# A change to a kernel

A Trainium2 kernel in raw Bass. Each change is traced through the code before it is run; then its result is given, and at the end why.

## The inputs

From the reference program:

~~~python
D_MODEL = 2048
BATCH = 1
SEQ = 512
DEPTH = 2
HEAD_DIM = 64
WA_HEADS = 12
WA_KV_HEADS = 4
WA_WIDTH = WA_HEADS * HEAD_DIM
WA_KV_WIDTH = WA_KV_HEADS * HEAD_DIM
WINDOW = 128
WA_BLOCK = 128
T5_BUCKETS = 32
T5_MAX_DIST = 128
ML_HEADS = 4
ML_HEAD_DIM = 128
ML_WIDTH = ML_HEADS * ML_HEAD_DIM
ML_CHUNK = 64
NA_HEADS = 12
NA_WIDTH = NA_HEADS * HEAD_DIM
GRID_W = 64
NA_KH_MAX = 8
NA_KW = 16
MIX_WIDTH = WA_WIDTH + ML_WIDTH + NA_WIDTH
IN_SIZES = (
    WA_WIDTH, WA_KV_WIDTH, WA_KV_WIDTH, WA_WIDTH,
    ML_WIDTH, ML_WIDTH, ML_WIDTH, ML_WIDTH, ML_WIDTH, 4 * ML_HEADS,
    NA_WIDTH, NA_WIDTH, NA_WIDTH, NA_WIDTH,
)
IN_WIDTH = sum(IN_SIZES)
DEEPNORM_ALPHA = (2 * DEPTH) ** 0.25
DEEPNORM_BETA = (8 * DEPTH) ** -0.25
LN_EPS = 1e-5
kernel_name = "hybrid_bidir_wgqa_mlstm_natten_deepnorm"
_drawn_inputs = setup_inputs
def setup_inputs(seed: int = 0) -> dict:
    key = jax.random.key(seed)
    ks = jax.random.split(key, 14)
    nrm = jax.random.normal
    f32 = jnp.float32
    x = nrm(ks[0], (BATCH, SEQ, D_MODEL), f32)
    emb_ln_g = 1.0 + 0.02 * nrm(ks[1], (D_MODEL,), f32)
    emb_ln_b = 0.02 * nrm(ks[2], (D_MODEL,), f32)
    w_in = nrm(ks[3], (DEPTH, D_MODEL, IN_WIDTH), f32) * (D_MODEL ** -0.5)
    b_in = 0.02 * nrm(ks[4], (DEPTH, IN_WIDTH), f32)
    w_out = nrm(ks[5], (DEPTH, MIX_WIDTH, D_MODEL), f32) * (MIX_WIDTH ** -0.5) * DEEPNORM_BETA
    b_out = 0.02 * nrm(ks[6], (DEPTH, D_MODEL), f32)
    ln_g = 1.0 + 0.02 * nrm(ks[7], (DEPTH, D_MODEL), f32)
    ln_b = 0.02 * nrm(ks[8], (DEPTH, D_MODEL), f32)
    t5_bias = 0.1 * nrm(ks[9], (T5_BUCKETS, WA_HEADS), f32)
    sink = 0.5 * nrm(ks[10], (DEPTH, WA_HEADS), f32)
    ml_f_bias = (jnp.linspace(3.0, 6.0, ML_HEADS, dtype=f32)[None, None, :]
                 + 0.1 * nrm(ks[11], (DEPTH, 2, ML_HEADS), f32))
    ml_norm_g = 1.0 + 0.02 * nrm(ks[12], (DEPTH, ML_WIDTH), f32)
    na_rpb = 0.1 * nrm(ks[13], (DEPTH, NA_HEADS, 2 * NA_KH_MAX - 1, 2 * NA_KW - 1), f32)
    return {"x": x, "emb_ln_g": emb_ln_g, "emb_ln_b": emb_ln_b, "w_in": w_in, "b_in": b_in,
            "w_out": w_out, "b_out": b_out, "ln_g": ln_g, "ln_b": ln_b, "t5_bias": t5_bias,
            "sink": sink, "ml_f_bias": ml_f_bias, "ml_norm_g": ml_norm_g, "na_rpb": na_rpb}
def setup_inputs(seed=0):
    import zlib
    import numpy as np
    out = dict(_drawn_inputs(seed))
    spreads = {}
    factors = {'t5_bias': 26.338, 'sink': 47.319, 'ml_norm_g': 8.0, 'na_rpb': 8.0}
    for name, (base, spread) in spreads.items():
        noise = np.random.default_rng([zlib.crc32(name.encode()), seed]).standard_normal(out[name].shape)
        drawn = base * np.exp(spread * noise) if base else spread * noise
        out[name] = __import__('jax').numpy.asarray(drawn.astype(out[name].dtype))
    for name, factor in factors.items():
        out[name] = (out[name] * factor).astype(out[name].dtype)
    return out
~~~

## The kernel

This version passes the check below. Parts that the changes do not touch are left out, as marked.

~~~python
import math
from contextlib import ExitStack
import numpy as np
import concourse.bass as bass
from concourse import mybir
F32 = mybir.dt.float32
F32R = mybir.dt.float32r
ACT = mybir.ActivationFunctionType
ALU = mybir.AluOpType
P = 128
S = 512
D = 2048
DEPTH = 2
KC = D // P
# ... lines 15 to 18 left out
T_PROJ = 62
T_OUT = 16
T_ALL = T_PROJ + T_OUT
HALVES = 2 * T_ALL
EVACS = T_PROJ - 1
T_NA = 6
T_WA = T_NA + 24
T_ML = T_WA + 20
SLOTS = 12
PAIRS = 12
# ... lines 29 to 36 left out
WA_SCALE = 64 ** -0.5
ML_SCALE = 128 ** -0.5
# ... lines 39 to 44 stand in the diff
    return [-(-(i + 1) * SLOTS // (2 * n)) - 1 for i in range(2 * n)]
def wa_blocks(j):
    return list(range(max(j - 1, 0), min(j + 1, NTOK - 1) + 1))
def build(nc, x, wts, bcol, bout, lng, lnb, lngt, lnbt, t5, sink, fbias, mlg, rpb, c_ident, c_onehot, c_line,
          c_namask, c_diag, out, wline, nrm, grow):
    ctx = ExitStack()
    with ctx:
        def sb(name, shape, dt=F32):
            return ctx.enter_context(nc.sbuf_tensor(name, shape, dt))
        def sem(name):
            return ctx.enter_context(nc.semaphore(name))
# ... lines 56 to 71 left out
        on = work[:, 4608:5120]
        stage = work[:, 5120:5632]
# ... lines 74 to 76 left out
        kh = sb("kh", [P, 2, S], F32R)
        kl = sb("kl", [P, 2, S], F32R)
        vt = sb("vt", [P, 4 * NAW])
        vn = sb("vn", [P, 8 * P])
        vn1 = vn[:, 0:4 * (P + 1)].rearrange("p (j d) -> p j d", j=4)
# ... lines 82 to 89 left out
        bc = sb("bc", [P, T_PROJ])
        bneg = sb("bneg", [P, T_PROJ])
# ... lines 92 to 127 left out
        hi_ready = sem("hi_ready")
        lo_ready = sem("lo_ready")
# ... lines 130 to 136 stand in the diff
        s_done = sem("s_done")
        tr = sem("tr")
# ... lines 139 to 202 left out
        def bt_total(L, pair):
            if isinstance(pair, tuple):
                return L * BT_LAYER + pair[0] * BT_NA + BT_NA
            return L * BT_LAYER + 6 * BT_NA + (pair - 6) * 16 + 16
        def k_cols(t, j, na):
            if na:
# ... lines 209 to 212 left out
        def unit_keys(j, na):
            return NAW if na else len(wa_blocks(j)) * P
        block = ctx.enter_context(nc.Block())
        @block.sync
        def _(sp):
            def weight(L, t, first=False):
                row = sp.snap((L * T_ALL + t) * P) if not isinstance(t, int) or not isinstance(L, int) else (L * T_ALL + t) * P
                if not first:
                    sp.wait_ge(lo_ready, L * HALVES + (t - 2) * 2 + 2)
                return row
            def load_weight(L, t, slot, first=False):
                row = weight(L, t, first)
                sp.dma_start(raw[slot][:, :], wts[bass.ds(row, P), :]).then_inc(raw_in[slot], 16)
# ... lines 226 to 237 left out
            def load_wa_bias(L, s, b):
                base = sp.snap((s * 6 + b * 2) * 512)
                free = sp.to_reg(L * PAIRS + s * 3 + (7 + b))
                sp.wait_ge(line_st, 16)
                sp.wait_ge(bt_free, free)
                sp.dma_start(toep[:, 0:2 * WAW].rearrange("p (h w) -> p h w", h=2),
                             bass.AP(wline.tensor, offset=base, ap=[[1, P], [512, 2], [1, WAW]])).then_inc(bt_in, 16)
            def load_gates(L, h):
                src = [grow[32 * d + h:32 * d + h + 1, :] if isinstance(h, int) else grow[bass.ds(sp.snap(h + 32 * d), 1), :]
                       for d in range(2)]
                in_dram, free = sp.to_reg(L * 16 + 16), sp.to_reg(L * 4 + h + 1)
                sp.wait_ge(g_st, in_dram)
                sp.wait_ge(gb_free, free)
# ... lines 251 to 261 left out
            load_weight(0, 0, 0, first=True)
            load_weight(0, 1, 1, first=True)
# ... lines 264 to 268 left out
            with sp.Fori(0, DEPTH) as L:
# ... lines 270 to 276 left out
                for t in range(2, 4):
                    load_weight(L, t, t % 2)
# ... lines 279 to 282 left out
                for t in range(4, 6):
                    load_weight(L, t, t % 2)
                sp.wait_ge(g_rows, L + 1)
                sp.dma_start(grow, gF[0:64, :]).then_inc(g_st, 16)
                with sp.Fori(0, 6) as p:
                    load_na_bias(L, p)
                    for i in range(4):
# ... lines 290 to 299 stand in the diff
                    for i in range(4):
                        load_weight(L, h * 4 + (T_ML + i), i % 2)
                load_gates(L, 3)
                t = T_PROJ
                for j in range(NTOK):
                    for _ in range(3 if j == 0 else 1):
                        load_weight(L, t, t % 2)
# ... lines 307 to 314 left out
                with sp.Fori(3, 9) as i:
                    for a in range(2):
                        load_weight(L, i * 2 + (T_PROJ + a), a)
# ... lines 318 to 330 left out
        def _(pool):
# ... lines 332 to 334 left out
            def split_low(g, slot, halves=(0, 1)):
                for h in halves:
                    i = slot * 2 + h
                    pool.wait_ge(hi_ready, g * 2 + (h + 1))
                    pool.tensor_tensor(wlo[i][:, :], raw[slot][:, h * 1024:(h + 1) * 1024],
                                       whi[i][:, :].bitcast(F32), ALU.subtract).then_inc(lo_ready, 1)
            def x_low(L):
                for kc in XL_POOL:
                    i = kc // 4
                    if kc == 14:
                        split_low(L * T_ALL + 2, 0, (0,))
# ... lines 346 to 350 left out
                    pool.tensor_tensor(xl[:, kc, :], xt[kc % 4], xh[:, kc, :].bitcast(F32), ALU.subtract).then_inc(xl_p, 1)
            split_low(0, 0)
            split_low(1, 1)
            with pool.Fori(0, DEPTH) as L:
                x_low(L)
                split_low(L * T_ALL + 2, 0, (1,))
                split_low(L * T_ALL + 3, 1)
                with pool.Fori(2, T_ALL // 2 + 1) as i:
                    for a in range(2):
                        split_low(L * T_ALL + i * 2 + a, a)
            pool.wait_ge(vec_in, 16 * (3 * DEPTH + 2))
            for j in range(NTOK):
                r = rows[:, j, FIN:D]
# ... lines 364 to 368 left out
        def _(pe):
            def half(L, t, par, h, bank):
                i = par * 2 + h
                w_h = whi[i][:, :].rearrange("p (k c) -> p k c", c=P)
                w_l = wlo[i][:, :].rearrange("p (k c) -> p k c", c=P)
                for k in range(8):
                    kc = h * 8 + k
                    for n, (w, v) in enumerate(((w_h, xh), (w_h, xl), (w_l, xh))):
                        first = kc == 0 and n == 0
                        last = kc == KC - 1 and n == 2
                        if k == 0 and n == 0:
                            if first and bank is not None:
                                pe.wait_ge(evac, bank)
                            pe.wait_ge(lo_ready, L * HALVES + t * 2 + (h + 1))
                        mm = pe.matmul(bP[par][:, :], w[:, k, :], v[:, kc, :], start=first, stop=last)
# ... lines 384 to 394 stand in the diff
                        for _ in range(n):
                            next(gen)
                    yield run
                next(gen, None)
            def v_transposes(na, first=bM):
                for n in range(8 if na else 4):
# ... lines 401 to 409 stand in the diff
                    if u >= 2:
                        pe.wait_ge(tr, u0 + (u - 1))
                    W = unit_keys(j, na)
                    q = qs[:, hh, j * P:(j + 1) * P]
                    pe.matmul(bS[u % 2][:, 0:W], q, k_cols(kh[:, g, :], j, na), start=True, stop=False)
                    pe.matmul(bS[u % 2][:, 0:W], q, k_cols(kl[:, g, :], j, na), start=False, stop=True).then_inc(s_done, 1)
                def turn(u):
                    pe.wait_ge(ex, u0 + (u + 1))
                    n = unit_keys(u % 4, na) // P
# ... lines 419 to 421 left out
                def values(u):
                    hh, j = u // 4, u % 4
                    pe.wait_ge(ptc, u0 + (u + 1))
                    n = unit_keys(j, na) // P
                    for i in range(n):
                        if na:
# ... lines 428 to 430 left out
                        mm = pe.matmul(bO[:, j * P + 64 * hh:j * P + 64 * hh + 64], probT[u % 2][:, i * P:(i + 1) * P],
                                       vn[:, vi * P + c:vi * P + c + 64], start=(i == 0), stop=(i == n - 1))
                    mm.then_inc(pv, 1)
                for k in range(SLOTS):
                    next(feed)()
                    if k == 0:
                        pe.wait_ge(evac, ev)
# ... lines 438 to 444 stand in the diff
                        turn(k - 1)
                    if 2 <= k <= UNITS + 1:
                        if k == 2 and vidx is not None:
                            pe.wait_ge(vn_ready, vidx + 1)
                        values(k - 2)
                for fin in feed:
                    fin()
                pe.wait_ge(on_ready, L * 16 + pair + 1)
# ... lines 453 to 455 left out
            def ml_body(L, h, feed, ev, last=False):
                for k in range(SLOTS):
# ... lines 458 to 467 stand in the diff
                        for n, (w, f) in enumerate(((kh, 0), (kl, 0), (kh, 1), (kl, 1))):
                            mm = pe.matmul(bS[0][:, :], w[:, f, k * P:(k + 1) * P], qs[:, f, :], start=(n == 0), stop=(n == 3))
                        mm.then_inc(ml_s, 1)
                    if k == 0 and last:
                        next(feed)()
                    if 4 <= k <= 7:
                        j = k - 4
                        if j == 0:
                            pe.wait_ge(ml_w, L * 16 + h * 4 + 4)
                            pe.wait_ge(vn_ready, L * 12 + h + 9)
                        for i in range(j + 1):
                            o0 = sum(512 - P * a for a in range(i)) + (j - i) * P
                            pe.matmul(ml_out(j, 0), wf[:, o0:o0 + P], vn1[:, i, :], start=(i == 0), stop=(i == j))
                        for i in range(j, 4):
                            o0 = sum(P * (a + 1) for a in range(i)) + j * P
                            mm = pe.matmul(ml_out(j, 1), wb[:, o0:o0 + P], vn1[:, i, :], start=(i == j), stop=(i == 3))
                        mm.then_inc(ml_pv, 1)
                        if j == 0:
                            pe.wait_ge(ml_sg, L * 4 + h + 1)
                            for i in range(4):
                                mm = pe.transpose(bS[0][:, i * P:(i + 1) * P], sgt[:, i * P:(i + 1) * P], ident[:, :])
                            mm.then_inc(ml_sgt, 1)
                for fin in feed:
                    fin()
                pe.wait_ge(on_ready, L * 16 + h + (Y_ML + 1))
                for j in range(4):
                    mm = pe.transpose(bS[0][:, j * P:(j + 1) * P], on[:, j * P:(j + 1) * P], ident[:, :])
                mm.then_inc(on_tr, 1)
            def out_tile(L, nb, kq):
                for h in range(2):
# ... lines 498 to 500 left out
                    for j in range(NTOK):
                        for k in range(2):
                            kc = kq * 4 + h * 2 + k
                            for n, (w, v) in enumerate(((w_h, xh), (w_h, xl), (w_l, xh))):
                                if j == 0 and k == 0 and n == 0:
                                    pe.wait_ge(lo_ready, L * HALVES + (2 * (T_PROJ + nb * 4 + kq) + h + 1))
# ... lines 507 to 516 left out
                                yield
                if kq == 3:
                    pe.drain().then_inc(w_used, 1)
            def out_feeder(L):
                def steps():
                    for kq in range(3):
                        yield from out_tile(L, 0, kq)
                gen, total = steps(), 48 * 2 * 3 // 2
                for k in range(SLOTS):
                    def run(n=(k + 1) * total // SLOTS - k * total // SLOTS):
                        for _ in range(n):
                            next(gen)
                    yield run
# ... lines 530 to 541 left out
            with pe.Fori(0, DEPTH) as L:
                for kc in range(4):
                    x_turn(L, kc)
                for h in range(2):
# ... lines 546 to 548 left out
                    for k in range(8):
# ... lines 550 to 554 left out
                        for n, (w, v) in enumerate(((w_h, xh), (w_h, xl), (w_l, xh))):
# ... lines 556 to 563 left out
                for t in range(2, 6):
                    for h in range(2):
                        for _ in half(L, t, t % 2, h, L * EVACS + (t - 2) if t > 3 else None):
                            pass
                    if t == 4:
# ... lines 569 to 571 left out
                        for n, src in enumerate((gI, gT)):
# ... lines 573 to 576 left out
                need = pe.to_reg(L + 1)
                pe.wait_ge(line_sb, 1)
# ... lines 579 to 590 stand in the diff
                    ml_body(L, h, feeder(L, [h * 4 + (T_ML + i) for i in range(4)]), L * EVACS + h * 4 + (T_ML - 1))
                ml_body(L, 3, out_feeder(L), L * EVACS + (T_ML + 12 - 1), last=True)
# ... lines 593 to 599 left out
        def _(act):
            def split_high(L, t, par, h, first=False):
                if h == 0:
                    act.wait_ge(raw_in[par], L * (8 * T_ALL) + (t - par) * 8 + 16)
# ... lines 604 to 610 stand in the diff
                if kind == "v":
                    act.activation(vt[:, 0:S], src, ACT.Identity, bias=bc[:, col]).then_inc(evac, 1)
                elif kind == "vn":
                    for i in range(2):
                        win = bass.AP(src.tensor, offset=src.offset + NA_START[2 * i],
                                      ap=[list(src.ap[0]), [8, 2], [64, 8], [1, 32]])
                        mm = act.activation(vt[:, i * 512:(i + 1) * 512].rearrange("p (w r c) -> p w r c", w=2, r=8),
                                            win, ACT.Identity, bias=bc[:, col])
                    mm.then_inc(evac, 1)
                elif kind == "o":
                    act.activation(sg[:, bass.ds(oi, 1), :].rearrange("p a s -> p (a s)"), src, ACT.Exp,
                                   bias=bneg[:, col], scale=-1.0)
# ... lines 623 to 630 stand in the diff
                                       bias=bc[:, col])
                    else:
                        dst = kh if kind == "k" else qs
                        for out_, p0, p1 in ((stage, 0, P), (dst[:, 0, :], 0, 64), (dst[:, 1, :], 64, P)):
                            o_, i_ = out_[p0:p1, :], src[p0:p1, :]
                            if kind == "qn":
                                o_ = o_.rearrange("p (j r c) -> p r j c", j=4, r=8)
                                i_ = i_.rearrange("p (r j c) -> p r j c", r=8, j=4)
# ... lines 639 to 655 stand in the diff
                        act.wait_ge(pt_done, u0 + (u + 1))
                        if u >= 2:
                            act.wait_ge(pv, u0 + (u - 1))
                        act.activation(probT[u % 2][:, 0:W], bT[u % 2][:, 0:W], ACT.Copy).then_inc(ptc, 1)
                    if k < UNITS:
                        u = k
                        W = unit_keys(u % 4, na)
                        act.wait_ge(tr, u0 + (u + 1))
                        act.activation(prob[u % 2][:, 0:W], prob[u % 2][:, 0:W], ACT.Exp, bias=mneg[:, u:u + 1],
                                       scale=-1.0, accum_out=den[:, u:u + 1]).then_inc(ex, 1)
                    if k == UNITS and not na:
                        act.wait_ge(sk_in, L * 6 + pair - 5)
                        act.activation(esk[:, :], tsk[:, :], ACT.Exp).then_inc(sk_ex, 1)
# ... lines 669 to 671 left out
                act.wait_ge(v_ln, n)
                act.activation(r0[:, :], lnv[:, :], ACT.Exp, scale=-0.5).then_inc(v_rs, 1)
# ... lines 674 to 681 stand in the diff
                        for i in Y_SLOTS.get(k, ()):
                            y_high(L, i)
                    feed_slot(k, L, tiles)
                    if k < 4:
                        i = k
                        if i == 0:
                            act.wait_ge(gb_in, L * 128 + h * 32 + 32)
                            act.wait_ge(gd_ready, L * 4 + h + 1)
                        of = sum(512 - P * a for a in range(i))
                        ob = sum(P * (a + 1) for a in range(i))
                        act.activation(wf[:, of:of + P], gdiag[0][:, i * P:(i + 1) * P], ACT.Exp, bias=ah[:, 0, i:i + 1])
                        if i < 3:
                            act.activation(wf[:, of + P:of + 512 - P * i], gbc[0][:, (i + 1) * P:512], ACT.Exp, bias=ah[:, 0, i:i + 1])
                        if i:
                            act.activation(wb[:, ob:ob + P * i], gbc[1][:, 0:P * i], ACT.Exp, bias=ah[:, 1, i:i + 1])
                        act.activation(wb[:, ob + P * i:ob + P * (i + 1)], gdiag[1][:, i * P:(i + 1) * P], ACT.Exp,
                                       bias=ah[:, 1, i:i + 1]).then_inc(ml_e, 1)
                    if k == 9:
                        rsqrt(L * 5 + h + 2)
            def layer_norm(L):
# ... lines 702 to 706 left out
                normalise(0)
                for kc in range(KC):
# ... lines 709 to 715 stand in the diff
                        col = bass.ds(L * KC + kc, 1)
                        act.activation(xt[3], out_set[1][3][:, :], ACT.Identity, bias=lbt[:, col],
# ... lines 718 to 721 left out
                    act.activation(xh[:, kc, :], xt[kc % 4], ACT.Copy).then_inc(xh_ready, 1)
            act.preload_act_table_set("natural_log_exp_and_others")
            for t in range(2):
                for h in range(2):
                    split_high(0, t, t, h, first=True)
            act.wait_ge(c_in, N_CONST)
            with act.Fori(0, DEPTH) as L:
                layer_norm(L)
                split_high(L, 2, 0, 1)
                act.wait_ge(l_ready, L + 1)
                act.activation(graw, bM[:, :], ACT.Identity, bias=bc[:, 0:1])
                act.drain().then_inc(g_in, 1)
# ... lines 734 to 741 stand in the diff
                        cols = bM[:, :].rearrange("p (n j d x) -> p n j d x", n=2, j=4, d=2)[:, :, :, :, 0:4]
                        act.activation(acol[:, :].rearrange("p (j d h) -> p j d h", j=4, d=2), cols[:, 0], ACT.Copy)
                        act.activation(emcol[:, :].rearrange("p (j d h) -> p j d h", j=4, d=2), cols[:, 1], ACT.Exp)
                        act.drain().then_inc(g_col, 1)
                    split_high(L, t + 2, t % 2, 0)
# ... lines 747 to 787 stand in the diff
                split_high(L, T_PROJ + 5, 1, 1)
                with act.Fori(3, 9) as i:
                    for a in range(2):
                        for h in range(2):
                            split_high(L, i * 2 + (T_PROJ + a), a, h)
# ... lines 793 to 798 left out
        def _(dve):
            def silu(n, yi):
                dve.wait_ge(st_in, n)
                dve.tensor_scalar(stage, stage, 1e38, 1.0, ALU.min, ALU.add)
                dve.drain()
                dve.reciprocal(stage, stage)
# ... lines 805 to 828 stand in the diff
                dve.tensor_scalar(s_, s_, 1e38, 1.0, ALU.min, ALU.add)
                dve.drain()
                dve.reciprocal(s_, s_)
            def na_bias(hh):
                tab = toep[:, hh * 8 * NAT:(hh + 1) * 8 * NAT].rearrange("p (r w) -> p r w", r=8)
                for m, dl in enumerate(NA_DELTA):
# ... lines 835 to 839 left out
            def pair_body(L, pair, na, posts, vidx, b=0):
                u0 = dve.snap(L * (PAIRS * UNITS) + pair * UNITS)
                for k in range(SLOTS):
                    if k == 0:
                        if na:
                            dve.wait_ge(bt_in, bt_total(L, (pair,)))
                            na_bias(0)
                            dve.drain()
                        else:
                            dve.wait_ge(bt_in, L * BT_LAYER + pair * 16 + (6 * BT_NA - 6 * 16 + 16))
                            dve.tensor_copy(bias[:, 0:768], toep[:, 0:768])
                            col = dve.snap(pair * 2 - 12)
                            dve.tensor_scalar(nsk[:, :], snk[:, bass.ds(col, 2)], -1.0, None, ALU.mult)
                            dve.drain().then_inc(bt_free, 1)
                    if k == 1 and vidx is not None:
                        dve.wait_ge(vtr, vidx + 1)
                        dve.tensor_copy(vn[:, 0:512], bM[:, :])
                        if na:
                            dve.tensor_copy(vn[:, 512:1024], bO[:, :])
                        dve.drain().then_inc(vn_ready, 1)
                    if k == 2 and na:
                        na_bias(1)
                        dve.drain().then_inc(bt_free, 1)
                    if k < UNITS:
                        u, hh, j = k, k // 4, k % 4
                        W = unit_keys(j, na)
                        if na:
                            c0 = hh * 768 + NA_TABLE[j] * NAW
                            hi_, lo_ = c0 + NAW - 1, c0 - 1
                        else:
                            first = wa_blocks(j)[0] - (j - 1)
                            hi_ = hh * WAW + WAW - 1 - first * P
                            lo_ = hi_ - W
                        bslice = bias[:, hi_:(lo_ if lo_ >= 0 else None):-1]
                        start = 3e38 if na else nsk[:, hh:hh + 1]
# ... lines 875 to 880 left out
                    for f in posts.get(k, ()):
                        f()
                    if k == UNITS and not na:
                        dve.drain()
                        dve.tensor_tensor(tsk[:, :].rearrange("p (h j) -> p h j", h=2),
                                          mneg[:, :].rearrange("p (h j) -> p h j", h=2),
                                          nsk[:, :].unsqueeze(2).broadcast_to([P, 2, 4]), ALU.subtract)
                        dve.drain().then_inc(sk_in, 1)
                    if k == UNITS + 1:
                        dve.wait_ge(ex, u0 + UNITS)
                        if not na:
                            dve.wait_ge(sk_ex, L * 6 + pair - 5)
# ... lines 893 to 903 left out
                dve.wait_ge(on_tr, L * 16 + pair + 1)
                y = zy[:, bass.ds(pair, 1), :].rearrange("p a s -> p (a s)")
                if na:
# ... lines 907 to 913 left out
                for f in posts.get(SLOTS, ()):
# ... lines 915 to 925 left out
            def y_low(L, i):
                dve.wait_ge(yh_ready, L * 16 + (i + 1))
                dve.tensor_tensor(xl[:, i, :], zy[:, i, :], xh[:, i, :].bitcast(F32), ALU.subtract).then_inc(yl_ready, 1)
            def ml_body(L, h, posts, last=False):
                for k in range(SLOTS):
                    if last:
                        for i in Y_SLOTS.get(k, ()):
# ... lines 933 to 952 left out
                    if k < 4:
# ... lines 954 to 961 left out
                        dve.scalar_tensor_tensor(out=wb[:, ob:ob + P * (i + 1)], in0=s_[:, 0:P * (i + 1)], scalar=ML_SCALE,
                                                 in1=wb[:, ob:ob + P * (i + 1)], op0=ALU.mult, op1=ALU.mult)
# ... lines 964 to 971 stand in the diff
                    dve.tensor_copy(dn[:, 3 * b:3 * b + n],
# ... lines 973 to 995 left out
                    dve.bn_aggr(mv[:, j, :], stats[:, j * 6:j * 6 + 6])
# ... lines 997 to 1002 stand in the diff
                                      ALU.subtract, ALU.mult)
# ... lines 1004 to 1008 left out
                for f in posts.get(SLOTS, ()):
# ... lines 1010 to 1022 left out
            def layer_norm(L):
                norm_scale(L)
                def normalise(c):
                    for j in range(3):
                        r = rows[:, j, c * 512:(c + 1) * 512]
                        last = dve.tensor_scalar(r, r, mv[:, j, 0:1], rstd[:, j:j + 1], ALU.subtract, ALU.mult)
                    last.then_inc(ln_d, 1)
# ... lines 1030 to 1034 left out
                def low(kc):
                    dve.wait_ge(xt_d, L * 12 + (3 * (kc // 4) + kc % 4 + 1))
                    dve.wait_ge(xh_ready, L * 16 + (kc + 1))
                    dve.tensor_tensor(xl[:, kc, :], xt[kc % 4], xh[:, kc, :].bitcast(F32), ALU.subtract).then_inc(xl_d, 1)
# ... lines 1039 to 1059 left out
            with dve.Fori(0, DEPTH) as L:
# ... lines 1061 to 1076 left out
                dve.scalar_tensor_tensor(out=gF[0:64, :], in0=gF[0:64, :], scalar=0.0, in1=gT[0:64, :], op0=ALU.min, op1=ALU.subtract)
# ... lines 1078 to 1082 left out
                dve.tensor_tensor(gI[0:64, :], gI[0:64, :], graw[0:64, :], ALU.subtract)
# ... lines 1084 to 1087 left out
                dve.tensor_scalar(gF[0:64, :], gF[0:64, :], -1.0, None, ALU.mult)
                dve.drain()
                dve.tensor_tensor(gT[0:64, :], gF[0:64, :], graw[0:64, :], ALU.subtract)
                dve.drain().then_inc(g_rows, 1)
                silu(L * STAGED + 1, 0)
                split_k(L * STAGED + 2)
                split_q(L * STAGED + 3)
                def posts(st, yi):
                    return {6: [lambda: silu(st + 1, yi)], 9: [lambda: split_k(st + 2)], SLOTS: [lambda: split_q(st + 3)]}
                with dve.Fori(0, 6) as p:
# ... lines 1098 to 1109 stand in the diff
                ml_body(L, 3, {}, last=True)
# ... lines 1111 to 1131 left out
            for j in range(NTOK):
                r = rows[:, j, 0:FIN]
                dve.scalar_tensor_tensor(out=r, in0=r, scalar=mv[:, j, 0:1], in1=cb[1][:, 0:FIN], op0=ALU.subtract, op1=ALU.mult)
# ... lines 1135 to 1138 left out
(WA_Q, WA_K, WA_V, WA_Z, ML_Q, ML_K, ML_V, ML_O, ML_Z, ML_IF, NA_Q, NA_K, NA_V, NA_Z) = (
    np.concatenate([[0], np.cumsum(SIZES)[:-1]]).tolist())
def tile_columns():
    cols = [None, None]
    def step(v, z, k, q, i):
        return [v + P * i, z + P * i, k + P * i, q + P * i]
    for i in range(6):
        cols += step(NA_V, NA_Z, NA_K, NA_Q, i)
# ... lines 1147 to 1154 stand in the diff
        cols += step(ML_V, ML_Z, ML_K, ML_Q, h)
    assert len(cols) == T_PROJ
    return cols
def kernel(x, emb_ln_g, emb_ln_b, w_in, b_in, w_out, b_out, ln_g, ln_b, t5_bias, sink, ml_f_bias,
           ml_norm_g, na_rpb):
    import concourse.bacc as bacc
    from concourse.bass_utils import run_bass_kernel_spmd
    f = np.float32
    cols = tile_columns()
    n_tiles = DEPTH * T_ALL + 2
    wts = np.zeros((n_tiles, P, D), f)
    bcol = np.zeros((DEPTH, P, T_PROJ), f)
    gate_rows = [32 * g + h for g in range(4) for h in range(4)]
    y_rows = np.concatenate([np.arange(1280, 2048), np.arange(0, 768), np.arange(768, 1280)])
    for l in range(DEPTH):
        wk = w_in[l].reshape(KC, P, -1)
        for t, c in enumerate(cols):
            tile = wts[l * T_ALL + t].reshape(P, KC, P)
            if c is not None:
# ... lines 1174 to 1179 left out
        wts[l * T_ALL + T_PROJ:(l + 1) * T_ALL] = wo.transpose(3, 0, 2, 1, 4).reshape(T_OUT, P, D)
# ... lines 1181 to 1191 left out
    for m, (q0, k0) in enumerate(((0, 0), (16, 8), (48, 32))):
# ... lines 1193 to 1200 left out
    arrays = dict(
        x=x.reshape(S, D), wts=wts.reshape(n_tiles * P, D), bcol=bcol.reshape(DEPTH * P, T_PROJ), bout=b_out,
# ... lines 1203 to 1209 left out
    args = {k: nc.dram_tensor(f"in_{k}", v.shape, F32, kind="ExternalInput").ap() for k, v in arrays.items()}
    out = nc.dram_tensor("out_0", (S, D), F32, kind="ExternalOutput").ap()
    wline = nc.dram_tensor("window_lines", (12, 512), F32, kind="Internal").ap()
    nrm = nc.dram_tensor("normalised_rows", (S, D), F32, kind="Internal").ap()
    grow = nc.dram_tensor("gate_rows", (64, S), F32, kind="Internal").ap()
# ... lines 1215 to 1217 left out
~~~

## The check

Each version is built for the chip and then run in the instruction-level simulator with its race detector on. The run must end, and the outputs must be finite and agree with the reference within bounds. A version can fail by a data race, a semaphore race, a deadlock, NaN or inf, wrong values, a read of memory that it has not written, or a refusal by the build. The simulator fills memory that was never written with NaN and refuses most reads of bytes that still belong to an earlier tile.

## Change 1, to the kernel above

~~~diff
--- before.py
+++ after.py
@@ -39,6 +39,8 @@
 XL_DVE = (0, 4, 8, 9, 12, 13)
 XL_POOL = tuple(kc for kc in range(KC) if kc not in XL_DVE)
 ST_NA, ST_WA, ST_ML, STAGED = 3, 21, 35, 44
+ZQ_NA, ZQ_WA, ZQ_ML, ZQ = 2, 14, 26, 32
+K_NA, K_WA, K_ML, KS = 1, 7, 9, 12
 Y_SLOTS = {0: (0, 1), 1: (2, 3), 2: (4, 5), 3: (6, 7), 4: (8,), 5: (9, 10), 6: (11, 12), 7: (13, 14)}
 Y_WA, Y_ML = 6, 12
 def half_slots(n):
@@ -130,7 +132,9 @@
         w_used = sem("w_used")
         evac = sem("evac")
         st_in = sem("st_in")
-        st_out = sem("st_out")
+        zq_out = sem("zq_out")
+        k_low = sem("k_low")
+        k_out = sem("k_out")
         o_in = sem("o_in")
         bt_in = sem("bt_in")
         bt_free = sem("bt_free")
@@ -290,10 +294,10 @@
                         load_weight(L, p * 4 + (T_NA + i), i % 2)
                 with sp.Fori(0, 2) as s:
                     t = T_WA
-                    for b, n in enumerate((4, 2, 4)):
+                    for b, n in enumerate((3, 3, 4)):
                         load_wa_bias(L, s, b)
                         for i in range(n):
-                            load_weight(L, s * 10 + t, i % 2)
+                            load_weight(L, s * 10 + t, t % 2)
                             t += 1
                 with sp.Fori(0, 3) as h:
                     load_gates(L, h)
@@ -384,11 +388,11 @@
                         if k == 7 and n == 2:
                             mm.then_inc(w_used, 1)
                         yield
-            def feeder(L, tiles):
+            def feeder(L, tiles, par=0):
                 def steps():
                     for i, t in enumerate(tiles):
                         for h in range(2):
-                            yield from half(L, t, i % 2, h, L * EVACS + (t - 2))
+                            yield from half(L, t, (i + par) % 2, h, L * EVACS + (t - 2))
                 gen, total = steps(), 48 * len(tiles)
                 for k in range(SLOTS):
                     def run(n=(k + 1) * total // SLOTS - k * total // SLOTS):
@@ -401,9 +405,9 @@
                     bank = first if n < 4 else bO
                     mm = pe.transpose(bank[:, (n % 4) * P:(n % 4 + 1) * P], vt[:, n * P:(n + 1) * P], ident[:, :])
                 mm.then_inc(vtr, 1)
-            def pair_body(L, pair, tiles, na, ev, staged, b=0, vidx=None):
+            def pair_body(L, pair, tiles, na, ev, zq, ks, b=0, vidx=None):
                 u0 = pe.snap(L * (PAIRS * UNITS) + pair * UNITS)
-                feed = feeder(L, tiles)
+                feed = feeder(L, tiles, b % 2)
                 def scores(u):
                     hh, j = u // 4, u % 4
                     g = hh if na else (2 * b + hh) // 3
@@ -438,7 +442,8 @@
                         if vidx is not None:
                             pe.wait_ge(gated, L * 16 + pair)
                             v_transposes(na)
-                        pe.wait_ge(st_out, staged)
+                        pe.wait_ge(k_out, ks)
+                        pe.wait_ge(zq_out, zq)
                     if k < UNITS:
                         scores(k)
                     if 1 <= k <= UNITS:
@@ -458,10 +463,11 @@
                     if k or not last:
                         next(feed)()
                     if k == 0:
-                        pe.wait_ge(evac, ev)
+                        pe.wait_ge(evac, ev - 3)
                         pe.wait_ge(gated, L * 16 + h + Y_ML)
                         v_transposes(False, bT[0])
-                        pe.wait_ge(st_out, L * STAGED + h * 3 + ST_ML)
+                        pe.wait_ge(k_out, L * KS + h + K_ML)
+                        pe.wait_ge(zq_out, L * ZQ + h * 2 + ZQ_ML)
                     if k < 4:
                         if k:
                             pe.wait_ge(ml_w, L * 16 + h * 4 + k)
@@ -579,12 +585,12 @@
                 pe.wait_ge(g_col, need)
                 with pe.Fori(0, 6) as p:
                     pair_body(L, p, [p * 4 + (T_NA + i) for i in range(4)], True,
-                              L * EVACS + p * 4 + 5, L * STAGED + p * 3 + ST_NA, vidx=L * 12 + p)
+                              L * EVACS + p * 4 + 5, L * ZQ + p * 2 + ZQ_NA, L * KS + p + K_NA, vidx=L * 12 + p)
                 with pe.Fori(0, 2) as s:
                     t = T_WA
-                    for b, n in enumerate((4, 2, 4)):
+                    for b, n in enumerate((3, 3, 4)):
                         pair_body(L, s * 3 + (6 + b), [s * 10 + (t + i) for i in range(n)], False,
-                                  L * EVACS + s * 10 + (t - 1), L * STAGED + s * 7 + (ST_WA + 2 * b), b=b,
+                                  L * EVACS + s * 10 + (t - 1), L * ZQ + s * 6 + (ZQ_WA + 2 * b), L * KS + s + K_WA, b=b,
                                   vidx=(L * 12 + s + 6) if b == 0 else None)
                         t += n
                 with pe.Fori(0, 3) as h:
@@ -604,7 +610,7 @@
                 if not first:
                     act.wait_ge(w_used, L * HALVES + (t - 2) * 2 + (h + 1))
                 act.activation(whi[par * 2 + h][:, :], raw[par][:, h * 1024:(h + 1) * 1024], ACT.Copy).then_inc(hi_ready, 1)
-            def take(L, t, par, kind, yi=None, oi=None, st=None):
+            def take(L, t, par, kind, yi=None, oi=None, free=None):
                 act.wait_ge(w_used, L * HALVES + t * 2 + 2)
                 src = bP[par][:, :]
                 col = bass.ds(t, 1)
@@ -623,8 +629,8 @@
                     act.drain().then_inc(o_in, 1)
                     act.sem_inc(evac, 1)
                 else:
-                    if st is not None:
-                        act.wait_ge(st_out, st)
+                    if free is not None:
+                        act.wait_ge(*free)
                     if kind == "z":
                         act.activation(stage, src, ACT.Exp, bias=bneg[:, col], scale=-1.0)
                         act.activation(zy[:, bass.ds(yi, 1), :].rearrange("p a s -> p (a s)"), src, ACT.Identity,
@@ -639,17 +645,28 @@
                             act.activation(o_, i_, ACT.Identity, bias=bc[p0:p1, col])
                     act.drain().then_inc(st_in, 1)
                     act.sem_inc(evac, 1)
-            def feed_slot(k, L, tiles):
+                    if kind == "k":
+                        double(kh)
+            def double(t):
+                act.activation(t[64:128, 0, :], t[0:64, 0, :], ACT.Copy)
+                act.activation(t[0:64, 1, :], t[64:128, 1, :], ACT.Copy)
+            def finish_k(L, n):
+                act.wait_ge(k_low, L * KS + n)
+                double(kl)
+                act.drain().then_inc(k_out, 1)
+            def feed_slot(k, L, tiles, par=0):
                 for i, c in enumerate(half_slots(len(tiles))):
                     if c == k:
                         t, kw = tiles[i // 2]
                         if i % 2 and kw:
-                            take(L, t, (i // 2) % 2, **kw)
-                        split_high(L, t + 2, (i // 2) % 2, i % 2)
-            def pair_body(L, pair, tiles, na, b=0):
+                            take(L, t, (i // 2 + par) % 2, **kw)
+                        split_high(L, t + 2, (i // 2 + par) % 2, i % 2)
+            def pair_body(L, pair, tiles, na, b=0, ks=None):
                 u0 = act.snap(L * (PAIRS * UNITS) + pair * UNITS)
                 for k in range(SLOTS):
-                    feed_slot(k, L, tiles)
+                    feed_slot(k, L, tiles, b % 2)
+                    if k == 9 and ks is not None:
+                        finish_k(L, ks)
                     if 1 <= k <= UNITS:
                         u = k - 1
                         W = unit_keys(u % 4, na)
@@ -674,8 +691,10 @@
             def y_high(L, i):
                 act.wait_ge(gated, L * 16 + (i + 1))
                 act.activation(xh[:, i, :], zy[:, i, :], ACT.Copy).then_inc(yh_ready, 1)
-            def ml_body(L, h, tiles, last=False):
+            def ml_body(L, h, tiles, last=False, ks=None):
                 for k in range(SLOTS):
+                    if k == 11 and ks is not None:
+                        finish_k(L, ks)
                     if last:
                         if k == 0:
                             act.wait_ge(w_used, L * HALVES + 2 * T_PROJ)
@@ -709,7 +728,7 @@
                     i = kc // 4
                     if kc % 4 == 0 and i < 3:
                         normalise(i + 1)
-                    if kc == 14:
+                    if kc == 11:
                         split_high(L, 2, 0, 0)
                     if kc % 4 == 3:
                         act.wait_ge(x_tr, L * 16 + (kc + 1))
@@ -734,8 +753,8 @@
                 act.sem_inc(evac, 1)
                 for h in range(2):
                     split_high(L, 3, 1, h)
-                kinds = (dict(kind="vn"), dict(kind="z", yi=0), dict(kind="k", st=L * STAGED + 1),
-                         dict(kind="qn", st=L * STAGED + 2))
+                kinds = (dict(kind="vn"), dict(kind="z", yi=0), dict(kind="k", free=(zq_out, L * ZQ + 1)),
+                         dict(kind="qn"))
                 for t, kw in enumerate(kinds, 2):
                     if t == 5:
                         act.wait_ge(g_tr, L + 1)
@@ -747,41 +766,35 @@
                     if kw["kind"] == "z":
                         act.wait_ge(stored, L * 64 + 64)
                     take(L, t, t % 2, **kw)
+                    if kw["kind"] == "k":
+                        finish_k(L, 1)
                     split_high(L, t + 2, t % 2, 1)
                     if t == 2:
                         act.wait_ge(g_abs, L + 1)
                         act.activation(gT[0:64, :], gT[0:64, :], ACT.Exp, scale=-1.0).then_inc(g_e, 1)
                         act.wait_ge(g_e, L + 1)
                         act.activation(gT[0:64, :], gT[0:64, :], ACT.Ln, bias=1.0).then_inc(g_log, 1)
+                def zkq(t, yi, zq, q="q"):
+                    return [(t, dict(kind="z", yi=yi, free=(zq_out, L * ZQ + zq))),
+                            (t + 1, dict(kind="k", free=(zq_out, L * ZQ + zq + 1))),
+                            (t + 2, dict(kind=q))]
                 with act.Fori(0, 5) as p:
-                    st = L * STAGED + p * 3
-                    pair_body(L, p, [(p * 4 + T_NA, dict(kind="vn")),
-                                     (p * 4 + (T_NA + 1), dict(kind="z", yi=p + 1, st=st + ST_NA)),
-                                     (p * 4 + (T_NA + 2), dict(kind="k", st=st + (ST_NA + 1))),
-                                     (p * 4 + (T_NA + 3), dict(kind="qn", st=st + (ST_NA + 2)))], True)
-                pair_body(L, 5, [(T_NA + 20, dict(kind="v")),
-                                 (T_NA + 21, dict(kind="z", yi=6, st=L * STAGED + (ST_WA - 3))),
-                                 (T_NA + 22, dict(kind="k", st=L * STAGED + (ST_WA - 2))),
-                                 (T_NA + 23, dict(kind="q", st=L * STAGED + (ST_WA - 1)))], True)
+                    pair_body(L, p, [(p * 4 + T_NA, dict(kind="vn"))] +
+                              zkq(p * 4 + (T_NA + 1), p + 1, p * 2 + ZQ_NA, "qn"), True, ks=p + (K_NA + 1))
+                pair_body(L, 5, [(T_NA + 20, dict(kind="v"))] + zkq(T_NA + 21, 6, ZQ_NA + 10), True, ks=K_NA + 6)
                 act.wait_ge(g_st, L * 16 + 16)
                 with act.Fori(0, 2) as s:
-                    st = L * STAGED + s * 7
-                    def T(i):
-                        return s * 10 + (T_WA + i)
-                    pair_body(L, s * 3 + 6, [(T(0), dict(kind="o", oi=s * 2)), (T(1), dict(kind="o", oi=s * 2 + 1)),
-                                             (T(2), dict(kind="z", yi=s * 3 + 7, st=st + ST_WA)),
-                                             (T(3), dict(kind="q", st=st + (ST_WA + 1)))], False)
-                    pair_body(L, s * 3 + 7, [(T(4), dict(kind="z", yi=s * 3 + 8, st=st + (ST_WA + 2))),
-                                             (T(5), dict(kind="q", st=st + (ST_WA + 3)))], False)
-                    pair_body(L, s * 3 + 8, [(T(6), dict(kind="v")), (T(7), dict(kind="z", yi=s * 3 + 9, st=st + (ST_WA + 4))),
-                                             (T(8), dict(kind="k", st=st + (ST_WA + 5))),
-                                             (T(9), dict(kind="q", st=st + (ST_WA + 6)))], False)
+                    for b in range(2):
+                        t, zq = s * 10 + (T_WA + 3 * b), L * ZQ + s * 6 + (ZQ_WA + 2 * b)
+                        pair_body(L, s * 3 + (6 + b), [(t, dict(kind="o", oi=s * 2 + b)),
+                                                       (t + 1, dict(kind="z", yi=s * 3 + (7 + b), free=(zq_out, zq))),
+                                                       (t + 2, dict(kind="q", free=(zq_out, zq + 1)))], False, b)
+                    t = s * 10 + (T_WA + 6)
+                    pair_body(L, s * 3 + 8, [(t, dict(kind="v"))] +
+                              zkq(t + 1, s * 3 + 9, s * 6 + (ZQ_WA + 4)), False, 2, ks=s + (K_WA + 1))
                 with act.Fori(0, 3) as h:
-                    st = L * STAGED + h * 3
-                    ml_body(L, h, [(h * 4 + T_ML, dict(kind="v")),
-                                   (h * 4 + (T_ML + 1), dict(kind="z", yi=h + 13, st=st + ST_ML)),
-                                   (h * 4 + (T_ML + 2), dict(kind="k", st=st + (ST_ML + 1))),
-                                   (h * 4 + (T_ML + 3), dict(kind="q", st=st + (ST_ML + 2)))])
+                    t = h * 4 + T_ML
+                    ml_body(L, h, [(t, dict(kind="v"))] + zkq(t + 1, h + 13, h * 2 + ZQ_ML), ks=h + (K_ML + 1))
                 ml_body(L, 3, [(T_PROJ + i, None) for i in range(3)], last=True)
                 y_high(L, 15)
                 split_high(L, T_PROJ + 5, 1, 0)
@@ -805,24 +818,19 @@
                 dve.drain()
                 z = zy[:, bass.ds(yi, 1), :].rearrange("p a s -> p (a s)")
                 dve.tensor_tensor(z, z, stage, ALU.mult)
-                dve.drain().then_inc(st_out, 1)
-            def split_k(n):
-                dve.wait_ge(st_in, n)
+                dve.drain().then_inc(zq_out, 1)
+            def split_k(st):
+                dve.wait_ge(st_in, st)
                 for g in range(2):
-                    own, other = slice(64 * g, 64 * g + 64), slice(64 - 64 * g, 128 - 64 * g)
-                    dve.tensor_copy(kh[other, g, :], kh[own, g, :])
+                    own = slice(64 * g, 64 * g + 64)
                     dve.tensor_tensor(kl[own, g, :], stage[own, :], kh[own, g, :].bitcast(F32), ALU.subtract)
-                dve.drain()
-                for g in range(2):
-                    own, other = slice(64 * g, 64 * g + 64), slice(64 - 64 * g, 128 - 64 * g)
-                    dve.tensor_copy(kl[other, g, :], kl[own, g, :])
-                dve.drain().then_inc(st_out, 1)
+                dve.drain().then_inc(k_low, 1)
             def split_q(n):
                 dve.wait_ge(st_in, n)
                 for g in range(2):
                     own, other = slice(64 * g, 64 * g + 64), slice(64 - 64 * g, 128 - 64 * g)
                     dve.tensor_tensor(qs[other, g, :], stage[own, :], qs[own, g, :].bitcast(F32), ALU.subtract)
-                dve.drain().then_inc(st_out, 1)
+                dve.drain().then_inc(zq_out, 1)
             def sigmoid_o(n, oi):
                 dve.wait_ge(o_in, n)
                 s_ = sg[:, bass.ds(oi, 1), :].rearrange("p a s -> p (a s)")
@@ -964,8 +972,9 @@
                         dve.drain().then_inc(ml_w, 1)
                         if i == 3:
                             dve.sem_inc(gb_free, 1)
-                    for f in posts.get(k, ()):
-                        f()
+                    if k < 8:
+                        for f in posts.get(k, ()):
+                            f()
                 dve.wait_ge(ml_pv, L * 16 + h * 4 + 4)
                 for b, n in enumerate((3, 3, 2)):
                     bank = (bT[0], bT[1], bO)[b]
@@ -997,6 +1006,8 @@
                 dve.drain()
                 dve.tensor_scalar(ve[:, :], mv[:, :, 1], EPS, None, ALU.add)
                 dve.drain().then_inc(v_in, 1)
+                for f in posts.get(9, ()):
+                    f()
                 rsqrt_finish(L * 5 + h + 2)
                 for j in range(4):
                     dve.tensor_scalar(on[:, j * P:(j + 1) * P], on[:, j * P:(j + 1) * P], mv[:, j, 0:1], rstd[:, j:j + 1],
@@ -1098,12 +1109,11 @@
                     pair_body(L, p, True, posts(L * STAGED + p * 3 + ST_NA, p + 1), L * 12 + p)
                 with dve.Fori(0, 2) as s:
                     st = L * STAGED + s * 7 + ST_WA
-                    pair_body(L, s * 3 + 6, False, {3: [lambda: sigmoid_o(L * 4 + s * 2 + 1, s * 2)],
-                                                    6: [lambda: sigmoid_o(L * 4 + s * 2 + 2, s * 2 + 1)],
-                                                    9: [lambda: silu(st + 1, s * 3 + 7)],
-                                                    SLOTS: [lambda: split_q(st + 2)]}, L * 12 + s + 6, b=0)
-                    pair_body(L, s * 3 + 7, False, {6: [lambda: silu(st + 3, s * 3 + 8)],
-                                                    SLOTS: [lambda: split_q(st + 4)]}, None, b=1)
+                    for b in range(2):
+                        pair_body(L, s * 3 + (6 + b), False, {4: [lambda: sigmoid_o(L * 4 + s * 2 + (b + 1), s * 2 + b)],
+                                                              8: [lambda: silu(st + (2 * b + 1), s * 3 + (7 + b))],
+                                                              SLOTS: [lambda: split_q(st + (2 * b + 2))]},
+                                  L * 12 + s + 6 if b == 0 else None, b=b)
                     pair_body(L, s * 3 + 8, False, posts(st + 4, s * 3 + 9), None, b=2)
                 with dve.Fori(0, 3) as h:
                     ml_body(L, h, posts(L * STAGED + h * 3 + ST_ML, h + 13))
@@ -1147,8 +1157,8 @@
     cols += [WA_V, WA_Z, WA_K, WA_Q]
     for s in range(2):
         t = 3 * s
-        cols += [ML_O + P * 2 * s, ML_O + P * (2 * s + 1), WA_Z + P * (t + 1), WA_Q + P * (t + 1)]
-        cols += [WA_Z + P * (t + 2), WA_Q + P * (t + 2)]
+        for b in range(2):
+            cols += [ML_O + P * (2 * s + b), WA_Z + P * (t + b + 1), WA_Q + P * (t + b + 1)]
         if s == 0:
             cols += [WA_V + P, WA_Z + P * 3, WA_K + P, WA_Q + P * 3]
     for h in range(4):
~~~

### Trace

1. Hunks in order:
- Constants `ZQ*` and `K*` are added.
- `st_out` is split into `zq_out`, `k_low` and `k_out`.
- sync: the WA groups go from (4,2,4) to (3,3,4), with slot `t % 2`.
- PE `feeder` gets a parity. `pair_body` and `ml_body` wait on `k_out` and `zq_out`, and the ML evac wait becomes `ev - 3`.
- ACT: `take` gets `free`. `double` and `finish_k` do the cross-partition copies of `kh` and `kl`. Feed parity is added, `split_high(L, 2, 0, 0)` moves from kc 14 to 11, and the tile lists are rebuilt.
- DVE: `split_k` is shortened, the ML post at 9 moves behind `v_in`, and the WA posts move.
- Host: the column order changes.

2. Counts of `zq_out`. The opening z and q give 2 = `ZQ_NA`. Six NA pairs add 12, giving 14 = `ZQ_WA`. Each `s` adds 6, giving 26 = `ZQ_ML`. Three heads add 6, giving 32 = `ZQ`. PE pair p=0 waits for 2, p=5 for 12, WA s=1 b=2 for 14+6+4=24, and ML h=3 for 32. Each is exactly the total before that body.

3. Counts of `k_out`. The opening gives 1. NA bodies finish with `ks` p+2 (2..6) and then 7, the WA b=2 bodies give 8 and 9, and ML h=0..2 give 10, 11, 12 = `KS`. PE waits for p+1, s+7 and h+9. At s=1 that is 8, produced in s=0 b=2. The waits match the producers. `k_low` rises in step with `split_k`, so its one waiter always asks for the latest value.

4. `st_in` indices. The opening is 3, NA 18 (to 21), WA 7 per `s` (to 35), ML 9 (to 44). DVE in WA uses st+1, st+2 for b=0, st+3, st+4 for b=1, then `posts(st + 4)` gives +5, +6, +7. ACT emits z,q / z,q / z,k,q in that order. `o_in` gets s*2+b+1 in both places.

5. Is `stage` overwritten early? z waits for the previous q split (`zq`). k waits for silu (`zq + 1`). q after k has no `free`. In `pair_body`, `finish_k` stands at k=9, while q is taken at `half_slots(4)[7]` = 11. In `ml_body` it stands at k=11 ahead of `feed_slot`. In the opening it follows the k take. Each waits for `k_low`, which follows the drained read of `stage`. For b=0,1 the q has `free=(zq_out, zq + 1)`. The stage buffer is covered.

6. `kh` doubling. `take` drains after writing the own halves, then ACT copies [0:64]→[64:128] of group 0 and [64:128]→[0:64] of group 1. DVE meanwhile reads only `kh[own]`, so the partitions are disjoint. ACT may read and write SBUF, and the dtype is F32R on both sides, as in the removed `tensor_copy`. PE reads both halves only after `k_out`, whose drain follows both doubles. DVE's own `kl` writes are drained before `k_low`.

7. Could the doubles overwrite keys still read by PE? In pairs, the k take is at slot 8. ACT's slot 7 has already waited `tr` for u=7, which follows that score. In ML, the take waits for `w_used` of its third tile, which PE finishes in slot 8. The scores were issued in slots 0..3, and the Trainium skill (TensorE: Matmul & The Clock Gate) says matmuls complete in program order. So the old reads are finished.

8. Does `finish_k` form a cycle? In a pair, DVE's slot 9 post waits for the k `st_in` from ACT slot 8, then increments `k_low`. ACT slot 9 waits for that and nothing later. In ML, DVE order is `v_in`, `split_k`, `rsqrt_finish`. ACT order is k take at 8, `rsqrt` at 9 (needs `v_in`), `finish_k` at 11. DVE reaches `v_in` from `ml_pv`, incremented on PE slots 4..7, whose feeds need only earlier ACT slots. Silu at post 6 survives `k < 8`. In the opening, the k take already waits for silu, so DVE is past its gate work and only `split_k` remains. No loop is seen.

9. WA schedule. `half_slots(3)` = 1,3,5,7,9,11. o is taken at 3 and used at post 4, z at 7 and post 8, q at 11 and post SLOTS. DVE's post 8 precedes `sk_in`; ACT takes z at 7, before waiting for `sk_in` at 8. PE feeds 12 steps a slot, so half i completes in slot 2i+1, matching ACT's slots.

10. Parity. b=0 has tiles 30,31,32 at 0,1,0. b=1 has 33,34,35 with par=1, giving 1,0,1. b=2 has 36..39 at 0,1,0,1. Adding s*10 keeps parity, and sync uses `t % 2`. Evac waits use t-1 = 29, 32, 35. The columns are O, Z, Q per b, as the takes expect. The bias load of section b now precedes tile 33 instead of 34. Its `bt_free` value would have to be reached by DVE in pair 6 slot 0; tile 33 is first needed by ACT at slot 5. Some of the `bt_free` increments are in left-out lines, but the threshold per bias is unchanged.

11. ML `ev - 3`. For h=0 it is T_ML-4, the count after the evac of the v tile, so `vt` is complete before the transposes. `bT[0]` is guarded by `gated`. For h=3 the guard on all projection banks shrinks to 58 of 61. Could `out_feeder` overwrite `bP[1]` while ACT reads tile 61? With `last`, `next(feed)()` comes after the score block of slot 0, so after `zq_out` 32. That increment follows `st_in` of that q, which follows ACT's drain. `zq_out` 31 (silu) and `k_out` 12 cover tiles 59 and 60. The bank reads are ordered. The next v take, writing `vt`, waits for `w_used` of a tile completed after the transposes on PE.

12. `split_high` at kc 11. It waits for `w_used` L*HALVES+1 and tile 2's raw data. PE's first half needs xh and xl of kc 0..7. ACT has published 0..10 and called `normalise(3)` at kc 8. Pool's order reaches 7 before it needs 11, and DVE's share is 0 and 4. If turns run four ahead, turn 11 needs only data normalised earlier. The turn placement (lines 546 to 563) and sync lines 270 to 276 are left out, so this wait is not fully closed. Nothing printed ties half 0 to kc 11 or later. `whi[0]` is still protected by the same semaphore value.

13. Weighing. Counters, parities and buffers agree. The riskiest new access is ACT's undelayed q write of `stage`, closed by `act.wait_ge(k_low, L * KS + n)` ahead of it. The ML bank release is closed by `pe.wait_ge(zq_out, ...)`. The residual doubt is a deadlock around kc 11 in unprinted lines. The forecast is that the version passes.

Verdict before the run: it passes the check (chance of passing: 81 in 100).

### Result

The version passed the check.

## Why change 1 passed

A near version failed with a data race:

~~~text
RaceCondition: Serialization hazard (Pool instruction with Q7 core 4 writing SBUF partitions 64-79 then Pool instruction with Q7 core 0 writing SBUF partitions 64-79): the earlier instruction is Pool instruction #31 and engine Pool is only synchronized with Pool instructions through #27 when the current instruction issues; two Q7 cores both reading, or both writing, the same 16 SBUF partitions at the same time can corrupt data and hang the Pool engine (seen on trn2 hardware). Make the Pool engine wait for the earlier instruction's completion before it issues the current one.
Earlier instruction:
[cut]
~~~

From that version to this one (the hunks that bear on the fault; 10 others are left out):

~~~diff
--- before.py
+++ after.py
@@ -342,19 +343,4 @@
                     pool.tensor_tensor(wlo[i][:, :], raw[slot][:, h * 1024:(h + 1) * 1024],
                                        whi[i][:, :].bitcast(F32), ALU.subtract).then_inc(lo_ready, 1)
-            def split_k(L, n_staged):
-                pool.wait_ge(st_in, L * STAGED + n_staged)
-                halves = [(g, slice(64 * g, 64 * g + 64), slice(64 - 64 * g, 128 - 64 * g)) for g in range(2)]
-                for g, own, other in halves:
-                    pool.tensor_tensor(kl[own, g, :], stage[own, :], kh[own, g, :].bitcast(F32), ALU.subtract)
-                    pool.tensor_copy(kh[other, g, :], kh[own, g, :])
-                pool.drain()
-                for g, own, other in halves:
-                    pool.tensor_copy(kl[other, g, :], kl[own, g, :])
-                pool.drain().then_inc(k_out, 1)
-            def body(L, first, n_staged):
-                for i in range(4):
-                    split_low(L * T_ALL + first + (i + 2), i % 2)
-                    if i == 2:
-                        split_k(L, n_staged)
             def x_low(L):
                 for kc in XL_POOL:
@@ -374,14 +360,5 @@
                 split_low(L * T_ALL + 2, 0, (1,))
                 split_low(L * T_ALL + 3, 1)
-                body(L, 2, 2)
-                with pool.Fori(0, 6) as p:
-                    body(L, p * 4 + T_NA, p * 3 + (ST_NA + 2))
-                with pool.Fori(0, 2) as s:
-                    for i in range(6):
-                        split_low(L * T_ALL + s * 10 + (T_WA + 2 + i), i % 2)
-                    body(L, s * 10 + (T_WA + 6), s * 7 + (ST_WA + 6))
-                with pool.Fori(0, 3) as h:
-                    body(L, h * 4 + T_ML, h * 3 + (ST_ML + 2))
-                with pool.Fori(T_PROJ // 2 + 1, T_ALL // 2 + 1) as i:
+                with pool.Fori(2, T_ALL // 2 + 1) as i:
                     for a in range(2):
                         split_low(L * T_ALL + i * 2 + a, a)
@@ -669,4 +646,13 @@
                     act.drain().then_inc(st_in, 1)
                     act.sem_inc(evac, 1)
+                    if kind == "k":
+                        double(kh)
+            def double(t):
+                act.activation(t[64:128, 0, :], t[0:64, 0, :], ACT.Copy)
+                act.activation(t[0:64, 1, :], t[64:128, 1, :], ACT.Copy)
+            def finish_k(L, n):
+                act.wait_ge(k_low, L * KS + n)
+                double(kl)
+                act.drain().then_inc(k_out, 1)
             def feed_slot(k, L, tiles, par=0):
                 for i, c in enumerate(half_slots(len(tiles))):
@@ -828,4 +820,10 @@
                 dve.tensor_tensor(z, z, stage, ALU.mult)
                 dve.drain().then_inc(zq_out, 1)
+            def split_k(st):
+                dve.wait_ge(st_in, st)
+                for g in range(2):
+                    own = slice(64 * g, 64 * g + 64)
+                    dve.tensor_tensor(kl[own, g, :], stage[own, :], kh[own, g, :].bitcast(F32), ALU.subtract)
+                dve.drain().then_inc(k_low, 1)
             def split_q(n):
                 dve.wait_ge(st_in, n)
~~~

`double` moves k halves between partitions 0-63 and 64-127, and `stage`, from which `kl` is built, is overwritten by the next take. `act.wait_ge(k_low, L * KS + n)` holds ACT until DVE has drained its `kl` and its reads of `stage`; the q take comes later on ACT. `act.drain().then_inc(k_out, 1)` follows both doublings, and PE waits at `pe.wait_ge(k_out, ks)`.

The near version did this work on Pool. `split_low` writes all partitions from start 0, so core 4 writes 64-79. A write starting at partition 64 gives 64-79 to core 0. Pool's `split_k` had such writes, likely first `pool.tensor_tensor`'s neighbour `pool.tensor_copy(kh[other, g, :], kh[own, g, :])` at g=0; the message does not name the pair. No wait on completion of the earlier Pool instruction stood between: the message puts #31 beyond the synchronised #27. The deciding rule is the message's: two Q7 cores may not both write the same 16 partitions unordered. The GPSIMD page agrees that consecutive Pool instructions are no barrier.

Here the printed Pool `tensor_tensor` code in `split_low` and `x_low` uses full-height tiles only. The 64-based accesses are on DVE and ACT, which have no Q7 cores.

The trace in hindsight. The forecast was right. Steps 5, 6 and 8 decided it: `stage` reuse, drained doublings and no wait cycle around `finish_k`. The counts recompute: `zq_out` 2, 14, 26, 32; `k_out` 1, 7, 9, 12; `st_in` 3, 21, 35, 44; for h=3, `ev - 3` is 58. The trace never asked how Pool's cores divide a 64-partition operand, the hazard of the near version. Step 12 rested on left-out lines around the turns, and step 10 partly on left-out `bt_free` increments; the pass settles both doubts for the simulator's run, not for the chip.

To carry over. When a split or copy on partition halves is placed on Pool beside full-height Pool work, count the Q7 cores from each operand's start partition and look for a completion wait or an explicit drain between the two. When it is placed on ACT and DVE, check the drain and semaphore at each handover.
